# Final RMS norm split between VectorE and GpSimd, with output stores issued from two queues

A Trainium2 kernel in raw Bass, reviewed for correctness before it was run.

## The reference

~~~python
import jax, jax.numpy as jnp
from jax import lax
import numpy as np
D_MODEL = 1024
BATCH = 1
SEQ = 256
DEPTH = 2
GRID_W = 64
CTX_LEN = 256
N_MIXERS = 3
MOD_CHUNKS = 6
NORM_EPS = 1e-6
SGU_CHUNK = 128
SGU_WIDTH = 2 * D_MODEL
SGU_GROUPS = 8
SGU_GROUP_DIM = SGU_WIDTH // SGU_GROUPS
POOL_WINDOWS = (2, 4, 8, 16)
POOL_WIDTH = D_MODEL
POOL_GROUPS = len(POOL_WINDOWS)
POOL_GROUP_DIM = POOL_WIDTH // POOL_GROUPS
HEAD_DIM = 128
N_Q_HEADS = D_MODEL // HEAD_DIM
N_KV_HEADS = 2
Q_PER_KV = N_Q_HEADS // N_KV_HEADS
AXIS_DIM = HEAD_DIM // 2
ROPE_THETA = 10000.0
ATTN_BLOCK = 128
PEER_HEADS = 8
PEER_KEYS = 128
PEER_EXPERTS = PEER_KEYS * PEER_KEYS
PEER_TOPK = 16
PEER_QDIM = 256
PEER_HALF = PEER_QDIM // 2
PEER_CHUNK = 128
kernel_name = 'hybrid_diffusion_sgu_pool_gqa_peer'
def _rmsnorm(x, gain):
    xf = x.astype(jnp.float32)
    y = xf * lax.rsqrt(jnp.mean(xf * xf, axis=-1, keepdims=True) + NORM_EPS)
    return (y * gain.astype(jnp.float32)).astype(x.dtype)
def _modulate(x, gain, shift, scale):
    return _rmsnorm(x, gain) * (1 + scale) + shift
def _gelu(x):
    return jax.nn.gelu(x, approximate=False)
def _sgu_mixer(h, w_in, v_gain, w_s, b_s, w_out):
    bsz, length, _ = h.shape
    z = _gelu(h @ w_in)
    u, v = z[..., :SGU_WIDTH], z[..., SGU_WIDTH:]
    v = _rmsnorm(v, v_gain).reshape(bsz, length // SGU_CHUNK, SGU_CHUNK, SGU_GROUPS, SGU_GROUP_DIM)
    sv = jnp.einsum('gpq,bnqgd->bnpgd', w_s, v) + b_s.T[:, :, None]
    return (u * sv.reshape(bsz, length, SGU_WIDTH)) @ w_out
def _pool_mixer(h, w_in, w_grp, scale, w_out):
    bsz, length, _ = h.shape
    z = (h @ w_in).astype(jnp.float32).reshape(bsz, length, POOL_GROUPS, POOL_GROUP_DIM)
    cs = jnp.concatenate([jnp.zeros_like(z[:, :1]), jnp.cumsum(z, axis=1)], axis=1)
    t = jnp.arange(length)[:, None]
    half = jnp.array(POOL_WINDOWS, dtype=jnp.int32)[None, :] // 2
    lo = jnp.clip(t - half, 0, length)
    hi = jnp.clip(t + half, 0, length)
    gidx = jnp.arange(POOL_GROUPS)[None, :]
    cnt = (hi - lo).astype(jnp.float32)[None, :, :, None]
    pooled = (cs[:, hi, gidx] - cs[:, lo, gidx]) / cnt - z
    y = jnp.einsum('blgc,gcd->blgd', pooled, w_grp.astype(jnp.float32)).reshape(bsz, length, POOL_WIDTH)
    y = (y * scale.astype(jnp.float32)).astype(h.dtype)
    return y @ w_out
def _axial_rope_tables(length):
    rows = length // GRID_W
    r, col = jnp.meshgrid(jnp.arange(rows), jnp.arange(GRID_W), indexing='ij')
    pos = jnp.stack([r.reshape(-1), col.reshape(-1)], axis=-1).astype(jnp.float32)
    freqs = ROPE_THETA ** (-jnp.arange(0, AXIS_DIM, 2, dtype=jnp.float32) / AXIS_DIM)
    ang = pos[:, :, None] * freqs
    return jnp.cos(ang), jnp.sin(ang)
def _apply_axial_rope(x, cos, sin):
    xf = x.astype(jnp.float32).reshape(*x.shape[:-1], 2, AXIS_DIM)
    x1, x2 = xf[..., :AXIS_DIM // 2], xf[..., AXIS_DIM // 2:]
    c = cos[None, :, None]
    s = sin[None, :, None]
    out = jnp.concatenate([x1 * c - x2 * s, x2 * c + x1 * s], axis=-1)
    return out.reshape(x.shape).astype(x.dtype)
def _attend(q, k, v):
    s = jnp.einsum('bqhgd,bkhd->bhgqk', q, k).astype(jnp.float32) * (HEAD_DIM ** -0.5)
    p = jax.nn.softmax(s, axis=-1).astype(v.dtype)
    return jnp.einsum('bhgqk,bkhd->bqhgd', p, v)
def _attn_mixer(h_lat, h_ctx, w_qkv, q_gain, k_gain, w_o, need_ctx):
    def project(h):
        b, l, _ = h.shape
        qkv = h @ w_qkv
        nq, nk = N_Q_HEADS * HEAD_DIM, N_KV_HEADS * HEAD_DIM
        q = _rmsnorm(qkv[..., :nq].reshape(b, l, N_Q_HEADS, HEAD_DIM), q_gain)
        k = _rmsnorm(qkv[..., nq:nq + nk].reshape(b, l, N_KV_HEADS, HEAD_DIM), k_gain)
        v = qkv[..., nq + nk:].reshape(b, l, N_KV_HEADS, HEAD_DIM)
        return q, k, v
    bsz, length, _ = h_lat.shape
    ctx_len = h_ctx.shape[1]
    q_lat, k_lat, v_lat = project(h_lat)
    q_ctx, k_ctx, v_ctx = project(h_ctx)
    cos, sin = _axial_rope_tables(length)
    q_lat = _apply_axial_rope(q_lat, cos, sin).reshape(bsz, length, N_KV_HEADS, Q_PER_KV, HEAD_DIM)
    k_lat = _apply_axial_rope(k_lat, cos, sin)
    keys = jnp.concatenate([k_lat, k_ctx], axis=1)
    vals = jnp.concatenate([v_lat, v_ctx], axis=1)
    qb = q_lat.reshape(bsz, length // ATTN_BLOCK, ATTN_BLOCK, N_KV_HEADS, Q_PER_KV, HEAD_DIM).swapaxes(0, 1)
    o = lax.map(lambda blk: _attend(blk, keys, vals), qb)
    y_lat = o.swapaxes(0, 1).reshape(bsz, length, N_Q_HEADS * HEAD_DIM) @ w_o
    y_ctx = None
    if need_ctx:
        qc = q_ctx.reshape(bsz, ctx_len, N_KV_HEADS, Q_PER_KV, HEAD_DIM)
        y_ctx = _attend(qc, k_ctx, v_ctx).reshape(bsz, ctx_len, N_Q_HEADS * HEAD_DIM) @ w_o
    return y_lat, y_ctx
def _peer(h, w_q, k1, k2, u_tab, v_tab):
    n_tok = h.shape[0]
    q = (h @ w_q).reshape(n_tok, PEER_HEADS, PEER_QDIM)
    s1 = jnp.einsum('thd,hnd->thn', q[..., :PEER_HALF], k1).astype(jnp.float32)
    s2 = jnp.einsum('thd,hnd->thn', q[..., PEER_HALF:], k2).astype(jnp.float32)
    v1, i1 = lax.top_k(s1, PEER_TOPK)
    v2, i2 = lax.top_k(s2, PEER_TOPK)
    cand = (v1[..., :, None] + v2[..., None, :]).reshape(n_tok, PEER_HEADS, PEER_TOPK * PEER_TOPK)
    cidx = (i1[..., :, None] * PEER_KEYS + i2[..., None, :]).reshape(n_tok, PEER_HEADS, PEER_TOPK * PEER_TOPK)
    best, pos = lax.top_k(cand, PEER_TOPK)
    eidx = jnp.take_along_axis(cidx, pos, axis=-1)
    gate = jax.nn.softmax(best, axis=-1).astype(h.dtype)
    def block(args):
        hc, ic, gc = args
        act = jnp.einsum('chkd,cd->chk', jnp.take(u_tab, ic, axis=0), hc)
        return jnp.einsum('chk,chkd->cd', _gelu(act) * gc, jnp.take(v_tab, ic, axis=0))
    nb = n_tok // PEER_CHUNK
    out = lax.map(block, (h.reshape(nb, PEER_CHUNK, -1),
                          eidx.reshape(nb, PEER_CHUNK, PEER_HEADS, PEER_TOPK),
                          gate.reshape(nb, PEER_CHUNK, PEER_HEADS, PEER_TOPK)))
    return out.reshape(n_tok, -1)
def setup_inputs(seed: int = 0) -> dict:
    key = jax.random.key(seed)
    ks = iter(jax.random.split(key, 32))
    def nrm(shape, scale):
        return jax.random.normal(next(ks), shape, jnp.float32) * scale
    d = D_MODEL
    n_sgu = len(range(0, DEPTH, N_MIXERS))
    n_pool = len(range(1, DEPTH, N_MIXERS))
    n_attn = len(range(2, DEPTH, N_MIXERS))
    qkv_w = (N_Q_HEADS + 2 * N_KV_HEADS) * HEAD_DIM
    return {
        'x': nrm((BATCH, SEQ, d), 1.0),
        'c': nrm((BATCH, d), 1.0),
        'ctx': nrm((BATCH, CTX_LEN, d), 1.0),
        'c_ctx': nrm((d,), 1.0),
        'ada_w': nrm((DEPTH, d, MOD_CHUNKS * d), 0.5 * d ** -0.5),
        'ada_b': nrm((DEPTH, MOD_CHUNKS * d), 0.02),
        'norm1_g': 1.0 + nrm((DEPTH, d), 0.05),
        'norm2_g': 1.0 + nrm((DEPTH, d), 0.05),
        'sgu_w_in': nrm((n_sgu, d, 2 * SGU_WIDTH), d ** -0.5),
        'sgu_v_gain': 1.0 + nrm((n_sgu, SGU_WIDTH), 0.05),
        'sgu_w_s': nrm((n_sgu, SGU_GROUPS, SGU_CHUNK, SGU_CHUNK), SGU_CHUNK ** -0.5),
        'sgu_b_s': 1.0 + nrm((n_sgu, SGU_GROUPS, SGU_CHUNK), 0.05),
        'sgu_w_out': nrm((n_sgu, SGU_WIDTH, d), SGU_WIDTH ** -0.5),
        'pool_w_in': nrm((n_pool, d, POOL_WIDTH), d ** -0.5),
        'pool_w_grp': nrm((n_pool, POOL_GROUPS, POOL_GROUP_DIM, POOL_GROUP_DIM), POOL_GROUP_DIM ** -0.5),
        'pool_scale': 1.0 + nrm((n_pool, POOL_WIDTH), 0.05),
        'pool_w_out': nrm((n_pool, POOL_WIDTH, d), POOL_WIDTH ** -0.5),
        'attn_w_qkv': nrm((n_attn, d, qkv_w), d ** -0.5),
        'attn_q_gain': 1.0 + nrm((n_attn, HEAD_DIM), 0.05),
        'attn_k_gain': 1.0 + nrm((n_attn, HEAD_DIM), 0.05),
        'attn_w_o': nrm((n_attn, N_Q_HEADS * HEAD_DIM, d), (N_Q_HEADS * HEAD_DIM) ** -0.5),
        'peer_w_q': nrm((DEPTH, d, PEER_HEADS * PEER_QDIM), d ** -0.5),
        'peer_k1': nrm((DEPTH, PEER_HEADS, PEER_KEYS, PEER_HALF), PEER_HALF ** -0.5),
        'peer_k2': nrm((DEPTH, PEER_HEADS, PEER_KEYS, PEER_HALF), PEER_HALF ** -0.5),
        'peer_u': nrm((DEPTH, PEER_EXPERTS, d), d ** -0.5),
        'peer_v': nrm((DEPTH, PEER_EXPERTS, d), PEER_HEADS ** -0.5),
        'final_gain': 1.0 + nrm((d,), 0.05),
    }
def reference(x, c, ctx, c_ctx, ada_w, ada_b, norm1_g, norm2_g, sgu_w_in, sgu_v_gain, sgu_w_s, sgu_b_s,
              sgu_w_out, pool_w_in, pool_w_grp, pool_scale, pool_w_out, attn_w_qkv, attn_q_gain, attn_k_gain,
              attn_w_o, peer_w_q, peer_k1, peer_k2, peer_u, peer_v, final_gain):
    bsz, seq, d = x.shape
    ctx_len = ctx.shape[1]
    x_lat, x_ctx = x, ctx
    for i in range(DEPTH):
        kind, j = i % N_MIXERS, i // N_MIXERS
        need_ctx = i < DEPTH - 1
        mod_lat = jnp.split((jax.nn.silu(c) @ ada_w[i] + ada_b[i])[:, None, :], MOD_CHUNKS, axis=-1)
        mod_ctx = jnp.split((jax.nn.silu(c_ctx) @ ada_w[i] + ada_b[i])[None, None, :], MOD_CHUNKS, axis=-1)
        h_lat = _modulate(x_lat, norm1_g[i], mod_lat[0], mod_lat[1])
        h_ctx = _modulate(x_ctx, norm1_g[i], mod_ctx[0], mod_ctx[1]) if (need_ctx or kind == 2) else None
        y_ctx = None
        if kind == 0:
            y_lat = _sgu_mixer(h_lat, sgu_w_in[j], sgu_v_gain[j], sgu_w_s[j], sgu_b_s[j], sgu_w_out[j])
            if need_ctx:
                y_ctx = _sgu_mixer(h_ctx, sgu_w_in[j], sgu_v_gain[j], sgu_w_s[j], sgu_b_s[j], sgu_w_out[j])
        elif kind == 1:
            y_lat = _pool_mixer(h_lat, pool_w_in[j], pool_w_grp[j], pool_scale[j], pool_w_out[j])
            if need_ctx:
                y_ctx = _pool_mixer(h_ctx, pool_w_in[j], pool_w_grp[j], pool_scale[j], pool_w_out[j])
        else:
            y_lat, y_ctx = _attn_mixer(h_lat, h_ctx, attn_w_qkv[j], attn_q_gain[j], attn_k_gain[j],
                                       attn_w_o[j], need_ctx)
        x_lat = x_lat + mod_lat[2] * y_lat
        if need_ctx:
            x_ctx = x_ctx + mod_ctx[2] * y_ctx
        f_lat_in = _modulate(x_lat, norm2_g[i], mod_lat[3], mod_lat[4]).reshape(bsz * seq, d)
        if need_ctx:
            f_ctx_in = _modulate(x_ctx, norm2_g[i], mod_ctx[3], mod_ctx[4]).reshape(bsz * ctx_len, d)
            f = _peer(jnp.concatenate([f_lat_in, f_ctx_in], axis=0), peer_w_q[i], peer_k1[i], peer_k2[i],
                      peer_u[i], peer_v[i])
            f_lat = f[:bsz * seq]
            x_ctx = x_ctx + mod_ctx[5] * f[bsz * seq:].reshape(bsz, ctx_len, d)
        else:
            f_lat = _peer(f_lat_in, peer_w_q[i], peer_k1[i], peer_k2[i], peer_u[i], peer_v[i])
        x_lat = x_lat + mod_lat[5] * f_lat.reshape(bsz, seq, d)
    return _rmsnorm(x_lat, final_gain)
_drawn_inputs = setup_inputs
def setup_inputs(seed=0):
    import zlib
    import numpy as np
    out = dict(_drawn_inputs(seed))
    spreads = {}
    factors = {'norm2_g': 2.966, 'sgu_v_gain': 4.01, 'sgu_b_s': 4.168, 'pool_scale': 4.04}
    for name, (base, spread) in spreads.items():
        noise = np.random.default_rng([zlib.crc32(name.encode()), seed]).standard_normal(out[name].shape)
        drawn = base * np.exp(spread * noise) if base else spread * noise
        out[name] = __import__('jax').numpy.asarray(drawn.astype(out[name].dtype))
    for name, factor in factors.items():
        out[name] = (out[name] * factor).astype(out[name].dtype)
    return out
~~~

## The kernel before

This version passed the check below.

Parts that the change does not touch are left out, as marked.

~~~python
from contextlib import ExitStack
import concourse.bass as bass
import numpy as np
from concourse import mybir
P = 128
D = 1024
KT = D // P
T = 256
TT = T // P
LAYERS = 2
CHUNKS = 6
EPS = 1e-6
SGU_W = 2048
SGU_FT = SGU_W // P
SGU_G = 8
HEADS = 8
KEYS = 128
TOPK = 16
HK = HEADS * TOPK
PG = 4
PAD = 8
EXP_TILES = KEYS
RAW = 4
BANKS = 4
HALF = 512
BAND = KEYS // 2
GRP = 8
NGRP = T // GRP
PAIRS = NGRP // 2
POOL_ORDER = [4, 5, 6, 7, 2, 3, 0, 1]
STREAM = [("w_v", 0, 16), ("w_u", 0, 16), ("w_out", 0, 16), ("w_q", 0, 16), ("u", 0, EXP_TILES), ("v", 0, EXP_TILES),
          ("p_in", 1, 8), ("p_out", 1, 8), ("w_q", 1, 16), ("u", 1, EXP_TILES), ("v", 1, EXP_TILES)]
BASE = {}
TOTAL = 0
# ... lines 35 to 37 left out
def build(nc, xt_d, c_d, ada_d, adab_d, n1_d, n2_d, fg_d, w_in_d, vg_d, ws_d, bs_d, w_out_d, p_in_d, p_grp_d,
# ... lines 39 to 41 left out
    ALU, ACT, AX = mybir.AluOpType, mybir.ActivationFunctionType, mybir.AxisListType
# ... lines 43 to 50 left out
    with ctx:
        def sb(name, shape, dt=fp32, at=None):
            return (at or ctx).enter_context(nc.sbuf_tensor(name, shape, dt))
        def sem(name):
            return ctx.enter_context(nc.semaphore(name))
        XT = sb("XT", [P, KT, T])
# ... lines 57 to 102 left out
        with ExitStack() as mix:
            UV = sb("UV", [P, 32, T], at=mix)
# ... lines 105 to 112 left out
            Z = sb("Z", [P, KT, PAD + T + PAD], at=mix)
# ... lines 114 to 132 left out
        with ExitStack() as tk:
            sb("under_topk", [P, 80 * T], at=tk)
            S = sb("S", [P, TT, 2 * HEADS, KEYS], at=tk)
# ... lines 136 to 139 left out
            C = sb("C", [P, HEADS, TOPK * TOPK], at=tk)
            M = sb("M", [P, HK // 2, TOPK], bf16, at=tk)
# ... lines 142 to 146 left out
        with ExitStack() as rr:
            R = sb("R", [P, EXP_TILES, T], at=rr)
# ... lines 149 to 151 left out
        ring = [ctx.enter_context(nc.psum_tensor(f"ring{b}", [P, 512], fp32)) for b in range(BANKS)]
        O = [ctx.enter_context(nc.psum_tensor(f"O{b}", [P, 512], fp32)) for b in range(2)]
        O23 = ctx.enter_context(nc.psum_tensor("O23", [P, D], fp32))
# ... lines 155 to 177 left out
        s_l0 = sem("s_l0")
        s_l1 = sem("s_l1")
        s_low = sem("s_low")
        s_low_p = sem("s_low_p")
        s_pe = sem("s_pe")
        s_bank_a = sem("s_bank_a")
        s_bank_v = sem("s_bank_v")
        s_res = sem("s_res")
        s_sq = sem("s_sq")
        s_ms = sem("s_ms")
        s_tot = sem("s_tot")
        s_std = sem("s_std")
        s_inv = sem("s_inv")
        s_rstd = sem("s_rstd")
        s_first_l = sem("s_first_l")
        s_unit = sem("s_unit")
        s_fraw = [sem(f"s_fraw{x}") for x in range(9)]
        s_gain = sem("s_gain")
        s_rooted = sem("s_rooted")
        s_xn = sem("s_xn")
        s_hf = sem("s_hf")
        s_hH = sem("s_hH")
        s_hin = sem("s_hin")
        s_vc = sem("s_vc")
        s_ssq = sem("s_ssq")
        s_vstd = sem("s_vstd")
        s_vn = sem("s_vn")
        s_mixed = sem("s_mixed")
        s_sv = sem("s_sv")
        s_gf = sem("s_gf")
        s_gH = sem("s_gH")
        s_gL = sem("s_gL")
        s_sc = sem("s_sc")
        s_scc = sem("s_scc")
        s_diff = sem("s_diff")
        s_exp = sem("s_exp")
        s_sel = sem("s_sel")
        s_selT = sem("s_selT")
        s_eq = sem("s_eq")
        s_one = sem("s_one")
        s_grid = sem("s_grid")
        s_gated = sem("s_gated")
        s_gH2 = sem("s_gH2")
# ... lines 221 to 227 left out
        s_vstep = sem("s_vstep")
        s_out = sem("s_out")
        block = ctx.enter_context(nc.Block())
        def pool_bank(n):
            return (O[0], O[1], O[2], O[3], ring[2], ring[3], O[0], O[1])[n]
        def gate_bank(g, tt):
            return (ring[0], ring[1], ring[2], ring[3], O[0], O[1], O[2], O[3])[2 * g + tt]
        def score_bank(b, tt):
            return O[2 * (b % 2) + tt]
        def wide_before(layer, t):
            return layer * WIDE_TILES + t - NARROW
        def modcol(layer, chunk, j=0, n=KT):
            at = (layer * CHUNKS + chunk) * KT + j
            return mod[:, at:at + n]
        wsn = sq[:, :, :].rearrange("p a b -> p (a b)").rearrange("p (c n) -> p c n", c=TT)
        MIX_AT = {3: (0, 1), 4: (2, 3), 5: (4, 5), 6: (6, 7), 8: (8, 9), 11: (10, 11), 13: (12, 13), 14: (14, 15)}
        HIGH_AT = {8: (0, 1), 9: (2, 3), 10: (4, 5), 11: (6, 7), 12: (8,), 13: (9, 10), 14: (11,), 15: (12, 13)}
        LOW_AT = {9: (0, 1), 10: (2, 3), 11: (4, 5), 12: (6, 7), 13: (8,), 14: (9, 10), 15: (11,)}
        bias_loads = [(adab[:, :], adab_d), (n1[:, :], n1_d)]
        small_loads = [(n2[:, :], n2_d), (fg[:, :], fg_d), (vg[:, :], vg_d), (ps[:, :], ps_d), (bs[:, :, :], bs_d),
                       (ws[:, :, :], ws_d)]
        BIAS, SMALL = 16 * len(bias_loads), 16 * len(small_loads)
        NORMS = 2 * LAYERS + 1
        ADA_FRONT, ADA_U0, ADA_V0, ADA_U1 = 2 * KT, 5 * KT, 6 * KT, 11 * KT
        ADA_U = (ADA_U0, ADA_U1)
        U_LOADS = (0, 2, 3, 4, 5, 6, 8, 9, 10, 11, 12, 13)
        U_ADA = (0, 1, 2, 4, 5, 6, 7, 8)
        OUT_LOADS = (6, 7, 9, 10, 11, 12)
        def gate_slot(m):
            return (m - ADA_FRONT + 2) % 6
        ADA_END = 12 * KT
        ADA_SLOTS = tuple(s for s in range(12) if s % 3 < 2)
        OUT_ADA = (1, 1, 1, 1, 1, 1, 0, 0, 1, 1, 0, 1, 1, 2, 0, 0)
        BLOCK_GROUPS = 3
        FRONT_RAW = range(3, 12)
        def raw_count(t):
            skipped = sum(x % RAW == t % RAW for x in FRONT_RAW)
            return 16 * (t // RAW + 1) - (16 * skipped if t >= FRONT_RAW.stop else 0)
        BLOCK_TILES = 4 * BLOCK_GROUPS
        V_LO, V_HI = BAND, 124
        W_V, W_U, W_OUT = BASE["w_v", 0], BASE["w_u", 0], BASE["w_out", 0]
        ACT_EVACS = 32
        QUERY_NARROW, QUERY_WIDE = 3, 13
        ACT_PER_LAYER = QUERY_NARROW + EXP_TILES
        SEARCH = BAND
        NARROW = 4
        WIDE_TILES = EXP_TILES - NARROW
        STEP_US = [1.71 + 1.32 * (n == 10) for n in range(23)]
        STEP_US += [2.38 + 1.5 * (n % 4 == 0) for n in range(16)] + [2.34, 2.34, 0.6, 2.9, 2.6] + [1.81, 2.5, 1.22] * 8 + [2.8]
        SUM_US, TILE_US, FIRST_SUM_US = 0.42, 2.84, 13.0
        SUMS_AFTER = {}
# ... lines 279 to 284 left out
        SUMS_REST = range(tile, BAND)
        GATE_UNIT = 2.0 ** 14
        HALVES = (0, BASE["p_in", 1] - BASE["u", 0])
        BY_POOL = (BASE["u", 0], BASE["u", 1] - SEARCH)
        WHOLE = (BASE["u", 0] + SEARCH, BASE["u", 1] + SEARCH - (BASE["p_in", 1] - BASE["u", 0] - SEARCH))
        @block.sync
        def _(sp):
# ... lines 292 to 317 left out
            sp.dma_start(csT[:, :], c_d).then_inc(s_first, 16)
            sp.dma_start(XT[:, :, :], xt_d).then_inc(s_x, 16)
            for g in range(4):
                if g == 0:
# ... lines 322 to 375 left out
                            load(src, base, i, s)
                    for k in range(KT):
                        for s in range(4):
                            load(src, base, BAND // 4 + k, s)
                        if k == 0:
                            sp.wait_ge(s_sel, layer + 1)
                        load_ada(ada_u, ADA_U[layer] + k)
                    done = BAND + 4 * KT
                if (name, layer) == ("v", 0):
                    with sp.Fori(0, V_LO // 4) as i:
                        for s in range(4):
                            load(src, base, i, s)
                    with sp.Fori(0, (V_HI - V_LO) // 12) as x:
                        for s in range(12):
                            load(src, base, 3 * x + V_LO // 4, s)
                            if s in ADA_SLOTS:
                                load_ada_v(x, ADA_SLOTS.index(s))
                    done = V_HI
                with sp.Fori(done // 4, tiles // 4) as i:
                    for s in range(4):
                        load(src, base, i, s)
            for p in range(4):
                sp.wait_ge(s_hf, p + 1)
                sp.dma_start(out_d[:, 2 * p:2 * p + 2, :], hf[:, 2 * p:2 * p + 2, :]).then_inc(s_out, 16)
            sp.wait_ge(s_out, 64)
        @block.gpsimd
        def _(pool):
            pool.memset(ident[:, :], 0.0).then_inc(s_const, 1)
            pool.memset(mean_w[:, :], 1.0 / D).then_inc(s_const, 1)
            pool.memset(eps[:, :], EPS).then_inc(s_const, 1)
            pool.iota(iota[:, :], [[1, KEYS]], base=0, channel_multiplier=0,
                      allow_small_or_imprecise_dtypes=True).then_inc(s_const, 1)
            pool.wait_ge(s_const, 4)
            pool.affine_select(out=ident[:, :], in_=ident[:, :], compare_op=ALU.not_equal, fill=1.0, base=0,
                               pattern=[[-1, P]], channel_multiplier=1).then_inc(s_const, 1)
            def low_second(base, i, s, n=1, place=None):
                pool.wait_ge(s_h, 4 * i + (base + s + 1))
                nc.gpsimd.tensor_tensor(wL[s % RAW][:, HALF:], (place or raw[s % RAW])[:, HALF:],
                                        wH[s % RAW][:, HALF:].bitcast(fp32), ALU.subtract).then_inc(s_l1, n)
            def low_early(s, n=1):
                pool.wait_ge(s_h, W_OUT + s + 1)
                for at in range(0, D, 2 * P):
                    ins = nc.gpsimd.tensor_tensor(wL[s][:, at:at + 2 * P], raw[s][:, at:at + 2 * P],
                                                  wH[s][:, at:at + 2 * P].bitcast(fp32), ALU.subtract)
                ins.then_inc(s_l1, n)
            def low_out(i, s, n=1):
                pool.wait_ge(s_h, 4 * i + (W_OUT + s + 1))
                nc.gpsimd.tensor_tensor(wL[s][:, :], raw[s][:, :], wH[s][:, :].bitcast(fp32), ALU.subtract).then_inc(s_l1, n)
            def front_low(t):
                pool.wait_ge(s_h, t + 1)
                for at in (0, HALF):
                    src = front_raw[t - 3] if t in FRONT_RAW else raw[t % RAW]
                    nc.gpsimd.tensor_tensor(wL[t % RAW][:, at:at + HALF], src[:, at:at + HALF],
                                            wH[t % RAW][:, at:at + HALF].bitcast(fp32), ALU.subtract).then_inc(s_first_l, 1)
            def low_whole(base, i, s):
                pool.wait_ge(s_h, 4 * i + (base + s + 1))
                nc.gpsimd.tensor_tensor(wL[s % RAW][:, :], raw[s % RAW][:, :], wH[s % RAW][:, :].bitcast(fp32),
                                        ALU.subtract).then_inc(s_low_p, 1)
            for layer in range(LAYERS):
                base, end = (0, BASE["p_in", 1])[layer], BASE["u", layer]
                if layer == 0:
# ... lines 437 to 441 left out
                    low_out(0, 3)
                    with pool.Fori(1, 4) as i:
                        for s in range(4):
                            low_out(i, s)
                else:
                    for s in (2, 3):
                        low_second(base, 0, s)
                    pool.wait_ge(s_l1, BASE["w_q", 1] - HALVES[1])
                for t in range(16):
                    low_second(BASE["w_q", layer], 0, t, place=spare if t == 4 else None)
                with pool.Fori(0, SEARCH // 4) as i:
                    for s in range(4):
                        low_whole(end, i, s)
                if layer == 0:
                    low_second(BASE["p_in", 1], 0, 0)
                    low_second(BASE["p_in", 1], 0, 1)
                    pool.wait_ge(s_h, BASE["p_in", 1] + 3)
                    pool.wait_ge(s_acc, ADA_U1)
                    pool.dma_start(UV[:, 0:8, :], p_grp_d).then_inc(s_late, 16)
                    pool.wait_ge(s_pe, BASE["v", 0] + 116)
                    pool.dma_start(keys[:, 0], k1_d[1]).then_inc(s_late, 16)
                    pool.dma_start(keys[:, 1], k2_d[1]).then_inc(s_late, 16)
        @block.scalar
        def _(act):
            def split_high(base, i, s, place=None):
                act.wait_ge(s_raw[s % RAW], 16 * i + raw_count(base + s))
                nc.scalar.activation(wH[s % RAW][:, :], (place or raw[s % RAW])[:, :], ACT.Copy).then_inc(s_h, 1)
            def ahead(base, i, s):
                split_high(base, i, s + 3)
            def square(j):
                return nc.scalar.activation(sq[:, j, :], XT[:, j, :], ACT.Square).then_inc(s_sq, 1)
            def root(n):
                for tt in range(TT):
                    act.wait_ge(s_ms, TT * n + tt + 1)
                    nc.scalar.activation(std[:, tt:tt + 1], O[tt][:, 0:1], ACT.Sqrt, bias=eps[:, :]).then_inc(s_std, 1)
            def high_h(n, k):
                act.wait_ge(s_xn, KT * n + k + 1)
                nc.scalar.activation(hH[:, k, :], sq[:, k, :], ACT.Identity,
                                     bias=modcol(n // 2, 3 * (n % 2), k, 1)).then_inc(s_hH, 1)
            def norm(n):
                root(n)
                if n % 2:
                    split_high(BASE["w_q", n // 2], 0, 2)
                if n < NORMS - 1:
                    for k in range(KT):
                        high_h(n, k)
            def gated_high(f, count):
                act.wait_ge(s_gf, count)
                nc.scalar.activation(gH[:, f, :], UV[:, SGU_FT + f, :], ACT.Copy).then_inc(s_gH, 1)
            def warm():
                nc.scalar.activation(tick[:, 6:7], eps[:, :], ACT.Gelu)
# ... lines 493 to 505 left out
            def front_h(k):
# ... lines 507 to 510 left out
                act.wait_ge(s_gain, 2 * k + 1)
                nc.scalar.activation(sq[:, k, :], sq[:, k, :], ACT.Copy, scale=gs[:, 0, k:k + 1]).then_inc(s_xn, 1)
                act.wait_ge(s_acc, 2 * k + 2)
                nc.scalar.activation(modcol(0, 0, k, 1), modcol(0, 0, k, 1), ACT.Identity,
# ... lines 515 to 517 left out
            def front_high(t):
                if t in FRONT_RAW:
                    act.wait_ge(s_fraw[t - 3], 16)
                    if t >= RAW:
                        act.wait_ge(s_pe, t - RAW + 1)
                    nc.scalar.activation(wH[t % RAW][:, :], front_raw[t - 3][:, :], ACT.Copy).then_inc(s_h, 1)
                else:
                    split_high(W_V, 0, t)
# ... lines 526 to 534 left out
            for x in range(2):
                nc.scalar.activation(cond[:, x * HALF:x * HALF + HALF], O[2 + x][:, :], ACT.Copy).then_inc(s_cond, 1)
            warm()
            for layer in range(LAYERS):
                if layer == 0:
# ... lines 540 to 561 left out
                    for t in range(16):
# ... lines 563 to 568 left out
                        act.wait_ge(s_pe, W_U + t + 1)
                        nc.scalar.activation(UV[:, t, :], ring[t % 4][:, 0:T], ACT.Gelu).then_inc(s_bank_a, 1)
                        for f in HIGH_AT.get(t, ()):
                            gated_high(f, f + 1)
# ... lines 573 to 577 left out
                    for x in range(2):
                        nc.scalar.activation(O[2 + x][:, :], cond[:, x * HALF:x * HALF + HALF], ACT.Copy).then_inc(s_filled, 1)
                    for j in range(KT):
                        for kk in range(2):
# ... lines 582 to 641 left out
                for t in range(16):
# ... lines 643 to 648 left out
                    if t < QUERY_NARROW:
                        nc.scalar.activation(UV[:, t, :], ring[t % 4][:, 0:T], ACT.Copy).then_inc(s_bank_a, 1)
                    else:
                        nc.scalar.activation(UV[:, t, :], ring[t % 4][:, T:2 * T], ACT.Copy).then_inc(s_query, 1)
                def experts(lo, hi):
                    with act.Fori(lo // 4, hi // 4) as i:
                        for s in range(4):
# ... lines 656 to 659 left out
                def gelu(i, s):
                    row = R[:, ds(4 * i + (BAND + s), 1), :]
                    nc.scalar.activation(row, row, ACT.Gelu).then_inc(s_bank_a, 1)
                def search_experts(lo, hi, first=False):
                    with act.Fori(lo // 4, hi // 4) as i:
                        for s in range(4):
# ... lines 666 to 678 left out
                for t in range(40, 44):
# ... lines 680 to 683 left out
                    act.wait_ge(s_pe, BASE["u", layer] + t + 1)
                    nc.scalar.activation(R[:, t, :], ring[t % 4][:, T:2 * T], ACT.Copy).then_inc(s_hl, 1)
                    if t == 40:
                        act.wait_ge(s_diff, layer + 1)
# ... lines 688 to 692 left out
                for t in (BAND - 3, BAND - 2):
                    nc.scalar.activation(R[:, t, :], R[:, t, :], ACT.Gelu).then_inc(s_bank_a, 1)
                def wide_experts(lo, hi):
                    with act.Fori(lo // 4, hi // 4) as i:
                        for s in range(4):
# ... lines 698 to 709 left out
                def split_gated(i, s, first=False):
                    if not first:
                        act.wait_ge(s_pe, 4 * i + (BASE["v", layer] + s - 3))
                    nc.scalar.activation(gateH[s % 4][:, :], R[:, ds(4 * i + s, 1), :].rearrange("p a t -> p (a t)"),
                                         ACT.Copy).then_inc(s_gH2, 1)
                last = BAND // 4 - 1
                for s in range(4):
# ... lines 717 to 723 left out
                    act.wait_ge(s_pe, BASE["u", layer] + BAND + 4 * last + s + 1)
                    nc.scalar.activation(R[:, BAND + 4 * last + s, :], ring[s][:, T:2 * T], ACT.Copy).then_inc(s_hl, 1)
                act.wait_ge(s_sum, wide_before(layer, EXP_TILES))
                gelu(last, 3)
# ... lines 728 to 740 left out
                        act.wait_ge(s_gated, NGRP * (2 * layer + 2))
                    split_gated(last, s + 3)
                with act.Fori(last + 1, 31) as i:
                    for s in range(4):
                        ahead_gated(i, s)
                warm_root()
                ahead_gated(31, 0)
                if layer < LAYERS - 1:
                    for s in (1, 2):
                        ahead(base, 31, s)
                act.wait_ge(s_half, layer + 1)
                for tt in range(TT):
                    nc.scalar.activation(otok[:, tt, 0:512], O[2 * tt][:, :], ACT.Copy).then_inc(s_oc_a, 1)
                act.wait_ge(s_pe, base + EXP_TILES)
                nc.scalar.activation(otok[:, 1, 512:1024], O[3][:, :], ACT.Copy).then_inc(s_oc_a, 1)
                for j in range(KT):
                    act.wait_ge(s_res, KT * layer + j + 1)
                    square(j)
                if layer < LAYERS - 1:
                    ahead(base, 31, 3)
                norm(2 * layer + 2)
        @block.vector
        def _(dve):
            steps = [0]
            def step(ins):
                steps[0] += 1
                ins.then_inc(s_vstep, 1)
                return steps[0]
            def after(n):
                dve.wait_ge(s_vstep, n)
            def low_first(base, i, s, n=1, place=None):
                width = D if base < W_OUT and base + 4 * i + s < W_OUT else HALF
                dve.wait_ge(s_h, 4 * i + (base + s + 1))
                nc.vector.tensor_tensor(wL[s % RAW][:, 0:width], (place or raw[s % RAW])[:, 0:width],
                                        wH[s % RAW][:, 0:width].bitcast(fp32), ALU.subtract).then_inc(s_l0, n)
            def front_low(t):
                dve.wait_ge(s_h, t + 1)
                nc.vector.tensor_tensor(wL[t % RAW][:, :], raw[t % RAW][:, :], wH[t % RAW][:, :].bitcast(fp32),
                                        ALU.subtract).then_inc(s_l0, 4)
            def low_tile(base, i, s):
                dve.wait_ge(s_h, 4 * i + (base + s + 1))
                nc.vector.tensor_tensor(wL[s % RAW][:, :], raw[s % RAW][:, :], wH[s % RAW][:, :].bitcast(fp32),
                                        ALU.subtract).then_inc(s_low, 1)
# ... lines 784 to 787 left out
            def add_ada(tile, at):
                nc.vector.scalar_tensor_tensor(tile[:, :], tile[:, :], 1.0, cond[:, :], ALU.mult, ALU.mult,
                                               accum_out=mod[:, at:at + 1]).then_inc(s_acc, 1)
            def add_ada_psum(tile, at):
                both = O23[:, :]
                nc.vector.scalar_tensor_tensor(tile[:, :], tile[:, :], 1.0, both, ALU.mult, ALU.mult,
                                               accum_out=mod[:, at:at + 1]).then_inc(s_acc, 1)
            def ada_front(n):
# ... lines 796 to 803 left out
            def modulations(lo_chunk, hi_chunk, norms, unit=None):
                lo, hi = lo_chunk * KT, hi_chunk * KT
                dve.wait_ge(s_acc, hi)
                last = step(nc.vector.tensor_tensor(mod[:, lo:hi], mod[:, lo:hi], adab[:, lo:hi], ALU.add))
                after(last)
                if unit is not None:
                    last = step(nc.vector.tensor_scalar(mod[:, lo:hi], mod[:, lo:hi], unit, None, ALU.mult))
                for m in norms:
                    gain = (n1, n2)[m % 2]
                    last = step(nc.vector.scalar_tensor_tensor(gs[:, m, :], modcol(m // 2, 3 * (m % 2) + 1), 1.0,
                                                               gain[:, m // 2 * KT:m // 2 * KT + KT], ALU.add, ALU.mult))
                after(last)
            def inverse_root(n):
                dve.wait_ge(s_std, TT * (n + 1))
                nc.vector.reciprocal(inv[:, :], std[:, :]).then_inc(s_inv, 1)
            def scaled(n, k):
                nc.vector.scalar_tensor_tensor(sq[:, k, :], XT[:, k, :], gs[:, n, k:k + 1], O[2][:, 0:T], ALU.mult,
                                               ALU.mult).then_inc(s_xn, 1)
            def low_h(n, k):
                dve.wait_ge(s_hH, KT * n + k + 1)
                nc.vector.scalar_tensor_tensor(hL[:, k, :], sq[:, k, :], modcol(n // 2, 3 * (n % 2), k, 1),
                                               hH[:, k, :].bitcast(fp32), ALU.add, ALU.subtract).then_inc(s_hin, 1)
            def norm(n):
                inverse_root(n)
                dve.wait_ge(s_rstd, n + 1)
                if n == NORMS - 1:
                    for k in range(KT):
                        ins = nc.vector.scalar_tensor_tensor(hf[:, k, :], XT[:, k, :], fg[:, k:k + 1], O[2][:, 0:T], ALU.mult,
                                                             ALU.mult)
                        if k % 2:
                            ins.then_inc(s_hf, 1)
                    return
                scaled(n, 0)
                scaled(n, 1)
                for k in range(KT):
                    low_h(n, k)
                    if k + 2 < KT:
                        scaled(n, k + 2)
                    if k == 3 and n % 2:
                        low_first(BASE["w_q", n // 2], 0, 2)
                    if k == 3 and n == 2:
                        low_first(BASE["p_in", 1], 0, 2)
            def add_square(n, j):
                total = O[1][:, T:2 * T]
                if j < 2:
                    return
                dve.wait_ge(s_sq, KT * n + j)
                if j == 2:
                    after(step(nc.vector.tensor_tensor(total, sq[:, 0, :], sq[:, 1, :], ALU.add)))
                elif j < KT - 1:
                    after(step(nc.vector.tensor_tensor(total, total, sq[:, j - 1, :], ALU.add)))
                else:
                    nc.vector.tensor_tensor(sq[:, KT - 2, :], total, sq[:, KT - 2, :], ALU.add).then_inc(s_tot, 1)
            def residual(layer, chunk, j, bank, half=0):
                return nc.vector.scalar_tensor_tensor(XT[:, j, :], bank[:, half * T:half * T + T],
                                                      modcol(layer, chunk, j, 1), XT[:, j, :], ALU.mult, ALU.add)
            dve.wait_ge(s_const, 5)
            nc.vector.tensor_copy(iota_b[:, :], iota[:, :])
# ... lines 862 to 883 left out
            def rooted(k):
                nc.vector.tensor_tensor(sq[:, k, :], XT[:, k, :], O[1][:, 0:T], ALU.mult).then_inc(s_rooted, 1)
            ada_front(0)
            ada_front(1)
            inverse_root(0)
            dve.wait_ge(s_x, 16)
            dve.wait_ge(s_rstd, 1)
            rooted(0)
            rooted(1)
# ... lines 893 to 915 left out
            for layer in range(LAYERS):
                if layer == 0:
                    def gate_tile(f):
                        dve.wait_ge(s_mixed, f + 1)
                        g = f // (SGU_FT // SGU_G)
                        nc.vector.scalar_tensor_tensor(
                            hf[:, f % 8, :].rearrange("p (c t) -> p c t", c=TT),
                            O[f % 4][:, 0:T].rearrange("p (c t) -> p c t", c=TT), vg[:, f:f + 1],
                            bs[:, g:g + 1, :].to_broadcast([P, TT, P]), ALU.mult, ALU.add).then_inc(s_sv, 1)
                    def gate_by(f):
                        dve.wait_ge(s_sv, f + 1)
# ... lines 927 to 933 left out
                    for t in range(16):
# ... lines 935 to 943 left out
                        if t == 1:
# ... lines 945 to 947 left out
                            for c in range(TT):
                                nc.vector.tensor_scalar(wsn[:, c, :], ws[:, :, :].rearrange("p g t -> p (g t)"),
                                                        ssum[:, c:c + 1], None, ALU.mult).then_inc(s_vn, 1)
                        if t == 10:
                            modulations(2, 3, ())
# ... lines 953 to 980 left out
                else:
                    base = BASE["p_in", 1]
                    W = PAD + T + PAD
# ... lines 984 to 987 left out
                    def pooled_low(n):
                        dve.wait_ge(s_gH, SGU_FT + n + 1)
                        f = POOL_ORDER[n]
                        nc.vector.scalar_tensor_tensor(gL[:, n, :], pool_bank(n)[:, 0:T], ps[:, f:f + 1],
                                                       gH[:, n, :].bitcast(fp32), ALU.mult, ALU.subtract).then_inc(s_gL, 1)
                    def pool(j):
                        g = POOL_ORDER[j] // 2
                        dve.wait_ge(s_bank_v, 4 + KT + j + 1)
# ... lines 996 to 1062 left out
                def query_sum(t):
                    dve.wait_ge(s_query, QUERY_WIDE * layer + t - QUERY_NARROW + 1)
                    nc.vector.tensor_tensor(UV[:, t, :], ring[t % 4][:, 0:T], UV[:, t, :], ALU.add).then_inc(s_query_sum, 1)
                for t in range(16):
                    if t == 2:
# ... lines 1068 to 1150 left out
                def times_gates(i, x, band):
                    dve.wait_ge(s_eq, 2 * i + ((2 * layer + band) * NGRP + x + 1))
                    gates = selG[:, ds(2 * GRP * i + GRP * x, GRP), :, :]
                    nc.vector.tensor_tensor(
                        oneA[x][:, :, :, :].rearrange("p t g (n two) -> p t g n two", two=2),
                        oneE[:, :, None, :].to_broadcast([P, GRP, 2, BAND]).rearrange("p t g (n two) -> p t g n two", two=2),
                        gates[:, :, :, None, :].to_broadcast([P, GRP, 2, BAND // 2, 2]), ALU.mult).then_inc(s_one, 1)
                def multiply(i, x, band):
                    dve.wait_ge(s_grid, 2 * i + ((2 * layer + band) * NGRP + x + 1))
                    r = R[:, band * BAND:(band + 1) * BAND, ds(2 * GRP * i + GRP * x, GRP)]
                    nc.vector.tensor_tensor(r, (O, ring)[band][x][:, :].rearrange("p (t n) -> p n t", t=GRP), r,
                                            ALU.mult).then_inc(s_gated, 1)
                def gate_step(i, s, band, first=False, last=False):
                    if s == 0:
# ... lines 1165 to 1294 left out
                for j in range(KT):
                    if j % 2 == 0:
                        dve.wait_ge(s_ot, layer * 4 + j // 2 + 1)
                    residual(layer, 5, j, ring[j // 2], j % 2).then_inc(s_res, 1)
                norm(2 * layer + 2)
        @block.tensor
        def _(pe):
# ... lines 1302 to 1350 left out
            def gate_block(g, s, kk):
# ... lines 1352 to 1369 left out
                if kk:
                    ins.then_inc(s_pe, 1)
            def stage(name, layer, emptied, before, lo=0, hi=None, **made):
                base = BASE[name, layer]
                tiles = {n: t for n, l, t in STREAM}[name]
# ... lines 1375 to 1378 left out
            def mean(n, j):
# ... lines 1380 to 1384 left out
                for tt in range(TT):
                    ins = mm(O[tt][:, 0:P], sq[:, j, tt * P:tt * P + P], mean_w[:, :], start=(j == first), stop=(j == KT - 1))
                    if j == KT - 1:
                        ins.then_inc(s_ms, 1)
            def spread(n, bank=None):
                pe.wait_ge(s_inv, n + 1)
                for tt in range(TT):
                    ins = mm((O[2] if bank is None else bank)[:, tt * P:tt * P + P], inv[:, tt:tt + 1].to_broadcast([P, P]), ident[:, :],
                             start=True, stop=True)
                ins.then_inc(s_rstd, 1)
            def keep_clock(n, bank=None):
                for _ in range(n):
# ... lines 1397 to 1447 left out
            for layer in range(LAYERS):
# ... lines 1449 to 1482 left out
                else:
                    def in_tile(j):
                        pe.wait_ge(s_bank_v, KT + j + 1)
                        tile_product(BASE["p_in", 1], j // 4, j % 4, ring[j % 4], hH, hL)
                    def out_blocks(j, lo, hi):
                        for k in range(lo, hi):
                            if k % 4 == 0:
# ... lines 1490 to 1564 left out
                def wide_product(base, i, s, bank, lows, made):
# ... lines 1566 to 1571 left out
                    ins.then_inc(s_pe, 1)
                def search_tiles(lo, hi, first=False):
                    with pe.Fori(lo // 4, hi // 4) as i:
                        for s in range(4):
# ... lines 1576 to 1635 left out
                        values(i, s)
                for s in range(4):
                    values(31, s, last=(s == 3))
                    if s == 2:
                        pe.wait_ge(s_gated, 2 * NGRP * (layer + 1))
                for j in range(KT):
                    if j == 0:
                        pe.wait_ge(s_oc_a, (TT + 1) * layer + TT)
                    if j == 4:
                        pe.wait_ge(s_oc_a, (TT + 1) * (layer + 1))
                        pe.wait_ge(s_oc_v, layer + 1)
                    for tt in range(TT):
                        ins = nc.tensor.transpose(ring[j // 2][:, (j % 2) * T + tt * P:(j % 2) * T + tt * P + P],
                                                  otok[:, tt, j * P:j * P + P], ident[:, :])
                    if j % 2:
                        ins.then_inc(s_ot, 1)
                for j in range(KT):
                    mean(2 * layer + 2, j)
                if layer == 0:
                    keep_clock(4, O[3])
                spread(2 * layer + 2)
                if layer == 0:
                    keep_clock(6, O[3])
def tiles_of(w, n_in):
    n = w.shape[-1]
    w = w.reshape(n_in, KT, P, n // P, P).transpose(3, 0, 2, 1, 4)
    return np.ascontiguousarray(w.reshape(n // P * n_in, P, KT * P))
def kernel(**inputs):
    import concourse.bacc as bacc
    from concourse.bass_utils import run_bass_kernel_spmd
    a = {k: np.asarray(v) for k, v in inputs.items()}
    def cols(w):
        return np.ascontiguousarray(w.reshape(-1, P).T)
    w_gate = a["sgu_w_in"][0][:, SGU_W:].reshape(4, 2, P, 4, HALF).transpose(0, 3, 2, 1, 4)
    w_gate = np.concatenate([w_gate[:, 0:3].reshape(12, P, KT * P), w_gate[:, 3].reshape(4, P, KT * P)])
    arrays = {
        "xt": np.ascontiguousarray(a["x"][0].reshape(T, KT, P).transpose(2, 1, 0)),
        "c": cols(a["c"]),
        "ada": np.ascontiguousarray(a["ada_w"].reshape(LAYERS, D, CHUNKS, KT, P).transpose(0, 2, 3, 4, 1)
                                    .reshape(LAYERS * CHUNKS * KT, P, D)),
        "adab": cols(a["ada_b"]),
        "n1": cols(a["norm1_g"]),
        "n2": cols(a["norm2_g"]),
        "fg": cols(a["final_gain"]),
        "w_in": np.concatenate([tiles_of(a["sgu_w_in"][0][:, :SGU_W], 1), w_gate]),
        "vg": cols(a["sgu_v_gain"]),
# ... lines 1682 to 1689 left out
        "p_out": tiles_of(a["pool_w_out"][0].reshape(KT, P, D)[POOL_ORDER].reshape(D, D), 1),
        "w_q": np.stack([tiles_of(a["peer_w_q"][i], 1) for i in range(LAYERS)]),
        "k1": np.ascontiguousarray(a["peer_k1"].transpose(0, 3, 1, 2)),
        "k2": np.ascontiguousarray(a["peer_k2"].transpose(0, 3, 1, 2)),
        "u": np.ascontiguousarray(a["peer_u"].reshape(LAYERS, EXP_TILES, P, KT, P).transpose(0, 1, 4, 3, 2)
                                  .reshape(LAYERS, EXP_TILES, P, KT * P)),
        "v": a["peer_v"].reshape(LAYERS, EXP_TILES, P, D),
    }
    nc = bacc.Bacc("TRN2", target_bir_lowering=False, num_devices=1)
    args = [nc.dram_tensor(f"in_{k}", v.shape, mybir.dt.from_np(v.dtype), kind="ExternalInput").ap()
            for k, v in arrays.items()]
    out = nc.dram_tensor("out_t", (P, KT, T), mybir.dt.float32, kind="ExternalOutput").ap()
# ... lines 1702 to 1705 left out
~~~

## The change

The last normalisation multiplied all eight feature tiles of `XT` by the final gain and the inverse root on VectorE, and SP stored them in four pieces. The change leaves five tiles to VectorE and gives three to GpSimd. GpSimd applies the gain as soon as each residual is ready, before the inverse root is known. TensorE spreads the inverse root a second time into `O[3]`, ScalarE copies it to SBUF for GpSimd, and ScalarE's queue stores the three tiles, which shortens the tail of the kernel.

~~~diff
--- before.py
+++ after.py
@@ -195,8 +195,11 @@
         s_gain = sem("s_gain")
         s_rooted = sem("s_rooted")
         s_xn = sem("s_xn")
         s_hf = sem("s_hf")
+        s_hf_p = sem("s_hf_p")
+        s_gained = sem("s_gained")
+        s_spread = sem("s_spread")
         s_hH = sem("s_hH")
         s_hin = sem("s_hin")
         s_vc = sem("s_vc")
         s_ssq = sem("s_ssq")
@@ -247,8 +250,10 @@
         small_loads = [(n2[:, :], n2_d), (fg[:, :], fg_d), (vg[:, :], vg_d), (ps[:, :], ps_d), (bs[:, :, :], bs_d),
                        (ws[:, :, :], ws_d)]
         BIAS, SMALL = 16 * len(bias_loads), 16 * len(small_loads)
         NORMS = 2 * LAYERS + 1
+        BY_DVE = 5
+        gained, spread_out = UV[:, 0:KT - BY_DVE, :], UV[:, KT - BY_DVE, :]
         ADA_FRONT, ADA_U0, ADA_V0, ADA_U1 = 2 * KT, 5 * KT, 6 * KT, 11 * KT
         ADA_U = (ADA_U0, ADA_U1)
         U_LOADS = (0, 2, 3, 4, 5, 6, 8, 9, 10, 11, 12, 13)
         U_ADA = (0, 1, 2, 4, 5, 6, 7, 8)
@@ -393,12 +398,12 @@
                     done = V_HI
                 with sp.Fori(done // 4, tiles // 4) as i:
                     for s in range(4):
                         load(src, base, i, s)
-            for p in range(4):
+            for p, (lo, hi) in enumerate(((0, 2), (2, 4), (4, BY_DVE))):
                 sp.wait_ge(s_hf, p + 1)
-                sp.dma_start(out_d[:, 2 * p:2 * p + 2, :], hf[:, 2 * p:2 * p + 2, :]).then_inc(s_out, 16)
-            sp.wait_ge(s_out, 64)
+                sp.dma_start(out_d[:, lo:hi, :], hf[:, lo:hi, :]).then_inc(s_out, 16)
+            sp.wait_ge(s_out, 80)
         @block.gpsimd
         def _(pool):
             pool.memset(ident[:, :], 0.0).then_inc(s_const, 1)
             pool.memset(mean_w[:, :], 1.0 / D).then_inc(s_const, 1)
@@ -460,8 +465,16 @@
                     pool.dma_start(UV[:, 0:8, :], p_grp_d).then_inc(s_late, 16)
                     pool.wait_ge(s_pe, BASE["v", 0] + 116)
                     pool.dma_start(keys[:, 0], k1_d[1]).then_inc(s_late, 16)
                     pool.dma_start(keys[:, 1], k2_d[1]).then_inc(s_late, 16)
+            for k in range(BY_DVE, KT):
+                pool.wait_ge(s_res, KT * (LAYERS - 1) + k + 1)
+                nc.gpsimd.tensor_scalar(gained[:, k - BY_DVE, :], XT[:, k, :], fg[:, k:k + 1], None, ALU.mult)\
+                    .then_inc(s_gained, 1)
+            pool.wait_ge(s_gained, KT - BY_DVE)
+            pool.wait_ge(s_spread, 1)
+            for k in range(BY_DVE, KT):
+                nc.gpsimd.tensor_tensor(hf[:, k, :], gained[:, k - BY_DVE, :], spread_out, ALU.mult).then_inc(s_hf_p, 1)
         @block.scalar
         def _(act):
             def split_high(base, i, s, place=None):
                 act.wait_ge(s_raw[s % RAW], 16 * i + raw_count(base + s))
@@ -758,8 +771,13 @@
                     square(j)
                 if layer < LAYERS - 1:
                     ahead(base, 31, 3)
                 norm(2 * layer + 2)
+            act.wait_ge(s_rstd, NORMS + 1)
+            nc.scalar.activation(spread_out, O[3][:, 0:T], ACT.Copy).then_inc(s_spread, 1)
+            for lo, hi in ((BY_DVE, BY_DVE + 1), (BY_DVE + 1, KT)):
+                act.wait_ge(s_hf_p, hi - BY_DVE)
+                act.dma_start(out_d[:, lo:hi, :], hf[:, lo:hi, :]).then_inc(s_out, 16)
         @block.vector
         def _(dve):
             steps = [0]
             def step(ins):
@@ -826,12 +844,12 @@
             def norm(n):
                 inverse_root(n)
                 dve.wait_ge(s_rstd, n + 1)
                 if n == NORMS - 1:
-                    for k in range(KT):
+                    for k in range(BY_DVE):
                         ins = nc.vector.scalar_tensor_tensor(hf[:, k, :], XT[:, k, :], fg[:, k:k + 1], O[2][:, 0:T], ALU.mult,
                                                              ALU.mult)
-                        if k % 2:
+                        if k % 2 or k == BY_DVE - 1:
                             ins.then_inc(s_hf, 1)
                     return
                 scaled(n, 0)
                 scaled(n, 1)
@@ -1653,9 +1671,11 @@
                     mean(2 * layer + 2, j)
                 if layer == 0:
                     keep_clock(4, O[3])
                 spread(2 * layer + 2)
-                if layer == 0:
+                if layer == LAYERS - 1:
+                    spread(2 * layer + 2, O[3])
+                else:
                     keep_clock(6, O[3])
 def tiles_of(w, n_in):
     n = w.shape[-1]
     w = w.reshape(n_in, KT, P, n // P, P).transpose(3, 0, 2, 1, 4)
~~~

## The check

The check is the build for the chip, then a run in the instruction-level simulator with its race detector on. The run must end, and the outputs must be finite and agree with the reference within bounds. The ways it can end:

A. it passes
B. a data race: two accesses to the same memory (SBUF, PSUM or DRAM) that nothing orders, a PSUM bank conflict among them
C. a semaphore race: a wait that different increments can meet, or an increment or clear that is not ordered with a wait and can change what the wait sees
D. deadlock or hang: instructions wait on each other for ever, whether the build finds the cycle, the simulator stops, or the run times out
E. NaN or inf turns up in an output or on the way
F. wrong values: finite, but they differ from the reference by more than the check allows
G. a read of memory that was never written or still holds another tile's data, or an access out of bounds
H. the build refuses the kernel: no space, an operand or instruction that the hardware rules do not allow, or a check of the builder such as low-precision accumulation
I. the chip stops the program with an error

## The review, before the run

**Scratch in `UV`.** `gained` is `UV[:, 0:3, :]` and `spread_out` is `UV[:, 3, :]`.
- `UV` shares its bytes with the first tiles of `R`, assuming both stacks start at the same base. The top-k buffers lie above `under_topk`, which is 80 tiles.
- `R[0:4]` is last read at the start of the layer-1 value stage, by `split_gated` and its low half.
- GpSimd first writes after `pool.wait_ge(s_res, KT * (LAYERS - 1) + k + 1)`. That residual follows `s_ot`, the transposes, the `otok` copies and the whole value stage, so the old readers are ordered.
- The placement of `otok` is not shown. Suppose it lay on `UV[0:8]`. `gained` would then cover `otok[:, 0, 0:768]`, which transposes 0 to 5 read. The k = 5 wait is `s_res` >= 14, which implies `s_ot` >= 7, so those transposes are done.

**`s_res` counts.** ScalarE already waits `KT * layer + j + 1` for the same residuals, so there are eight per layer. GpSimd waits for 14, 15 and 16, the residuals of tiles 5, 6 and 7. `XT` is not written again. `fg` arrived long before, and VectorE, which reads `fg` and increments `s_res`, orders that load for GpSimd.

**Bank `O[3]`.**
- Its previous reader is the ScalarE copy into `otok[:, 1, 512:1024]`. TensorE passes `pe.wait_ge(s_oc_a, (TT + 1) * (layer + 1))` at transpose 4, before the means and spreads.
- VectorE reads `O[2]` while TensorE writes `O[3]`. `O23` is 4 KiB per partition, so these are two separate banks. Layer 0 already overlaps them through `keep_clock(6, O[3])`.
- ScalarE is the only reader of the new spread.
- Each column half is a single started matmul. The second start clears written-bits but not data, exactly as in `O[2]`.

**`s_rstd`.** The five norms give 5. The second spread, taken only when `layer == LAYERS - 1`, gives 6. VectorE waits for 5 and ScalarE for `NORMS + 1` = 6. All increments come from TensorE in order. `inv` is not rewritten between the two spreads.

**GpSimd chain.**
- `s_gained` reaches 3 and GpSimd waits for 3 before it reads `gained`, so its own read-after-write is guarded.
- `s_spread` gets one increment and one wait.
- GpSimd reads the copy in SBUF, never PSUM, which the Trainium skill's PSUM page forbids to it.
- The writes of `hf[5:8]` come after the second spread, hence after all TensorE work and VectorE's `s_inv`. Earlier users of those bytes are finished, whatever `hf` shares storage with.

**Stores.**
- `s_hf` is incremented at k = 1, 3 and 4. SP waits for 1, 2 and 3 for slices 0:2, 2:4 and 4:5.
- `s_hf_p` reaches 3. ScalarE waits for 1 before slice 5:6 and for 3 before 6:8.
- The five slices cover 0:8 once each. `s_out` ends at 5 × 16 = 80 and SP waits for 80. Two queues feed it, but only the full total meets that wait.

**Deadlock.** GpSimd's new block follows its layer loop. Nothing upstream waits on it, only ScalarE's final stores and SP's last wait. The second spread needs only `s_inv` >= 5, which the first spread has already seen.

**Operands.**
- `tensor_scalar` with a `[P, 1]` fp32 scalar has the form already used on VectorE.
- `Copy` from PSUM to fp32 SBUF is used throughout.
- Plain ScalarE-queue DMAs are HWDGE on the Trainium skill's DMA page.
- Three more semaphores should stay under the 256 on the core, of which some are reserved.

**Numerics.** (x·g)·r replaces the fused product with the same factors in fp32; only rounding may differ. The scratch is written before every read.

**Least trust:** the reuse of `UV[:, 0:4, :]`, because its overlays are partly hidden. The `s_res` ordering covers the plausible ones.

Chances: A 93%, B 3%, C 1%, D 0.5%, E 0.3%, F 0.7%, G 0.5%, H 0.9%, I 0.1%.

Forecast: A.

## The result

The version passed the check. It also gave the right result on a Trainium2 chip.

## An earlier try

An earlier version of this change failed with a data race:

~~~text
PsumBankConflict: PSUM bank conflict (core 0): Activation READ(O23) and the earlier DVE READ(O23) both use PSUM bank 6, partitions 0-31, and nothing orders them: the earlier instruction is DVE instruction #2416 and engine Activation is only synchronized with DVE instructions through #2411. Two engines may not access one 2048-byte PSUM bank within the same 32-partition quadrant at the same time, reads included and whether or not their bytes overlap (here partitions 0-127 on DVE and 0-127 on Activation): the bank is one single-ported RAM per partition and the hardware does not arbitrate. On trn2 the NEFF runs to completion and NRT reports TRAINIUM_NC_ERROR_TYPE_PSUM_COLLISION (NRT_EXEC_COMPLETED_WITH_ERR, code 1004), a colliding read can return corrupted data and a colliding Activation or DVE write is mostly dropped; measured for every pairing of a PE write, an Activation read or write and a DVE read or write in one block, clean across quadrants and across banks. Order the two with a semaphore wait, or put them on different banks. (neuron-cc's scheduler fences such pairs, in a pass concourse does not run; Tile serializes the accesses to each PSUM bank.)
[cut]
~~~

From that version to this one:

~~~diff
--- before.py
+++ after.py
@@ -766,20 +766,20 @@
                     nc.scalar.activation(otok[:, tt, 0:512], O[2 * tt][:, :], ACT.Copy).then_inc(s_oc_a, 1)
                 act.wait_ge(s_pe, base + EXP_TILES)
                 nc.scalar.activation(otok[:, 1, 512:1024], O[3][:, :], ACT.Copy).then_inc(s_oc_a, 1)
                 for j in range(KT):
                     act.wait_ge(s_res, KT * layer + j + 1)
                     square(j)
                 if layer < LAYERS - 1:
                     ahead(base, 31, 3)
                 norm(2 * layer + 2)
-            act.wait_ge(s_rstd, NORMS)
-            nc.scalar.activation(spread_out, O[2][:, 0:T], ACT.Copy).then_inc(s_spread, 1)
+            act.wait_ge(s_rstd, NORMS + 1)
+            nc.scalar.activation(spread_out, O[3][:, 0:T], ACT.Copy).then_inc(s_spread, 1)
             for lo, hi in ((BY_DVE, BY_DVE + 1), (BY_DVE + 1, KT)):
                 act.wait_ge(s_hf_p, hi - BY_DVE)
                 act.dma_start(out_d[:, lo:hi, :], hf[:, lo:hi, :]).then_inc(s_out, 16)
         @block.vector
         def _(dve):
             steps = [0]
             def step(ins):
                 steps[0] += 1
                 ins.then_inc(s_vstep, 1)
@@ -1666,19 +1666,21 @@
                         ins = nc.tensor.transpose(ring[j // 2][:, (j % 2) * T + tt * P:(j % 2) * T + tt * P + P],
                                                   otok[:, tt, j * P:j * P + P], ident[:, :])
                     if j % 2:
                         ins.then_inc(s_ot, 1)
                 for j in range(KT):
                     mean(2 * layer + 2, j)
                 if layer == 0:
                     keep_clock(4, O[3])
                 spread(2 * layer + 2)
-                if layer == 0:
+                if layer == LAYERS - 1:
+                    spread(2 * layer + 2, O[3])
+                else:
                     keep_clock(6, O[3])
 def tiles_of(w, n_in):
     n = w.shape[-1]
     w = w.reshape(n_in, KT, P, n // P, P).transpose(3, 0, 2, 1, 4)
     return np.ascontiguousarray(w.reshape(n // P * n_in, P, KT * P))
 def kernel(**inputs):
     import concourse.bacc as bacc
     from concourse.bass_utils import run_bass_kernel_spmd
     a = {k: np.asarray(v) for k, v in inputs.items()}
~~~

## Which parts matter

Each of these was run through the same check:

- the change without its part at lines 397 to 400 (from `for p in range(4):`) of the kernel before: failed with a data race ("RaceCondition: Single-core race (core 0) / READ(hf) without proper synchronization with prior op WRITE(hf) which is Pool instruction #230, but this READ is only synchronized with Pool instructions through #226. The current op is SDMA packets on HWDGE queue of SP (qSPDynamicHW) engines 0,1,2,3,4,5,6,7,8,9,10,11,12,13,14,15 (#716 on engine 0). / Prior Instruction I-1358 :  PL TensorTensor wait:S[s_spread]>=1 out=[dt.float32@hf_set+1280:[[2048, 128], [1, 256]]] in=[dt.float32@UV_set:[[8192, 128], [1, 256]], dt.float32@UV_set+768:[[8192, 128], [1, 256]]] op=")
- the change without its part at lines 464 to 464 (from `@block.scalar`) of the kernel before: deadlocked ("DeadlockException: Deadlock detected! / simulate(): machine quiescent with 5 timeline(s) still parked — deadlock: /   core 0 I-12666: parked on SemWait { wait: SyncWait { sync_type: semaphore, id: 210, ant_name: Some("s_out"), wait_mode: sem_ge_imm, wait_value: Some(80), wait_reg: None }, receive_overhead_ns: 0 }")
- the change without its part at lines 762 to 762 (from `@block.vector`) of the kernel before: deadlocked ("DeadlockException: Deadlock detected! / simulate(): machine quiescent with 8 timeline(s) still parked — deadlock: /   core 0 I-12671: parked on SemWait { wait: SyncWait { sync_type: semaphore, id: 210, ant_name: Some("s_out"), wait_mode: sem_ge_imm, wait_value: Some(80), wait_reg: None }, receive_overhead_ns: 0 }")

## Why

**Bank of the inverse root.** This is the riskiest place, and the earlier try decides it. That try had ScalarE copy `O[2][:, 0:T]` after `act.wait_ge(s_rstd, NORMS)`, the event that also releases VectorE to read `O[2]` for `hf[:, k, :]`. Both engines then read one bank. The tool reported "Activation READ(O23) and the earlier DVE READ(O23) both use PSUM bank 6", and two reads are enough for that conflict.

The present version writes a second copy with `spread(2 * layer + 2, O[3])`. ScalarE reads `O[3]`, which is the other 2 KiB half of `O23`, so VectorE keeps `O[2]` alone.

**Count of the spreads.** Each spread ends in `ins.then_inc(s_rstd, 1)`. The five norms give 5, and the second spread under `if layer == LAYERS - 1:` gives 6. VectorE waits for 5 and ScalarE for `NORMS + 1` = 6. A wait for 5 on ScalarE would have let it read `O[3]` while TensorE could still be writing it (not run).

The old content of `O[3]` was read out earlier. TensorE passes `pe.wait_ge(s_oc_a, (TT + 1) * (layer + 1))` at transpose 4, before the means and spreads.

**Who stores which tile.** `s_hf` rises at k = 1, 3 and 4, and SP now stores 0:2, 2:4 and 4:5. With the SP part left out, the third store is `hf[:, 4:6, :]` behind `s_hf` >= 3, which covers only VectorE's tiles. The run failed on exactly this. It names a GpSimd write at `hf_set+1280`, and 1280 = 5 × 256 is tile 5.

In the full version ScalarE stores 5:6 after `s_hf_p` >= 1 and 6:8 after `s_hf_p` >= 3.

**The hand-over chain.** In code order, ScalarE increments `s_spread` and then waits for `s_hf_p`. GpSimd waits for `s_spread` and then increments `s_hf_p`. SP's last line is `sp.wait_ge(s_out, 80)`. SP issues 3 × 16 = 48 and ScalarE 2 × 16 = 32, so 80 is met exactly.

Two runs confirm that the GpSimd block and the ScalarE block are both needed, and both show SP parked on `s_out` >= 80.
- Without the GpSimd part, `s_hf_p` never rises and ScalarE's stores are never reached.
- Without the ScalarE part, `s_spread` never rises, GpSimd stops before its multiplications by `spread_out`, and ScalarE's stores are absent altogether.

**GpSimd's inputs.** `pool.wait_ge(s_res, KT * (LAYERS - 1) + k + 1)` is 14, 15 and 16 for k = 5, 6 and 7, the residuals of those tiles. `pool.wait_ge(s_gained, KT - BY_DVE)` is 3 and orders GpSimd's reads of `gained` after its own writes. Dropping the layer term would have made the waits 6, 7 and 8, which layer 0 already meets (not run).

**Scratch in `UV`.** The last-layer residual of tile 5 comes after the whole value stage and transposes 0 to 5, and those of tiles 6 and 7 after all eight transposes, so the value-stage readers of `R[0:4]` are done. The race detector found nothing there.

**What the evidence does not settle.** No shown run leaves out the second spread or the VectorE part alone. The exact overlays of `UV`, `otok` and `hf` are not printed, so their safety rests on the passing run and the ordering argument. No timing is shown, so any gain in speed is open.

## On a chip

This version is reported to have given the right result on a Trainium2 chip, so what is left open is other runs and the speed, on which nothing is shown. A simulator pass without its race detector would have said little about the earlier try: its tool message says that such a program runs to completion on trn2, returns code 1004 and can return corrupted data.

## The review in hindsight

The forecast was right. The deciding step was under "Bank `O[3]`": "VectorE reads `O[2]` while TensorE writes `O[3]`. `O23` is 4 KiB per partition, so these are two separate banks", together with "ScalarE is the only reader of the new spread". That goes by bank rather than by tensor name and names the readers of the new bank; the earlier try failed because two engines read one bank.

The store counts were also worked through with numbers: three `s_hf` steps, five slices and 80 on `s_out`. The runs with a part left out failed at those same links.

The review put its least trust in the reuse of `UV[:, 0:4, :]`. No shown run failed there; the shown data races were in PSUM and in the stores of `hf`. That choice was reasonable, since the overlays of `UV` are only partly visible, and the review closed it with the residual order. It might have said outright why a second spread is needed at all: a ScalarE copy from `O[2]` would have met VectorE's reads in one bank.

## What to carry to other kernels

When a value in PSUM gains a second reader on another engine, check the bank and not only the writer: ScalarE and VectorE reads of one bank and quadrant can collide if nothing orders them. A second copy in another bank, with its own count on the semaphore, is one way to part the readers; check that bank's earlier and concurrent users as well. When the work on an output is divided between engines, recheck that every store covers only tiles whose producer its semaphore counts, and that the final total equals the sum of all queues' increments.
